# A change to a kernel

A Trainium2 kernel in raw Bass. Each change is traced through the code before it is run; then its result is given, and at the end why.

## The inputs

From the reference program:

~~~python
D_MODEL = 1024
BATCH = 1
SEQ = 256
DEPTH = 1
DEC_BATCH = 8
DEC_SEQ = 8
PAST_LEN = 2048
PAGE_SIZE = 128
HEAD_DIM = 64
MIX_WIDTH = D_MODEL
CONV_CH = MIX_WIDTH // 4
CONV_K = 31
NSA_HEADS = MIX_WIDTH // 2 // HEAD_DIM
NSA_KV_HEADS = max(1, NSA_HEADS // 4)
GQA_GROUP = NSA_HEADS // NSA_KV_HEADS
CMP_BLOCK = 64
SEL_BLOCK = 64
N_SEL = 16
WINDOW = 512
Q_BLOCK = 64
FORCE_SCORE = 1e4
RET_HEADS = MIX_WIDTH // 4 // HEAD_DIM
RET_CHUNK = 128
N_EXPERTS = 32
TOP_K = 4
D_FF = D_MODEL
SWIGLU_LIMIT = 7.0
SWIGLU_ALPHA = 1.702
MOE_BLOCK = 128
PLE_DIM = 256
DEEPNORM_ALPHA = (2 * DEPTH) ** 0.25
DEEPNORM_BETA = (8 * DEPTH) ** -0.25
LN_EPS = 1e-5
NEG_INF = -1e30
TINY = 1e-30
COL_CONV = 2 * CONV_CH
COL_Q = NSA_HEADS * HEAD_DIM
COL_KV = 6 * NSA_KV_HEADS * HEAD_DIM
COL_GATE = 3 * NSA_HEADS
COL_RET = 4 * RET_HEADS * HEAD_DIM
IN_COLS = COL_CONV + COL_Q + COL_KV + COL_GATE + COL_RET
kernel_name = 'hybrid_conv_nsa_retention_moe_decoder_step'
~~~

The reference program's inputs, by name, type and shape:

~~~text
x_prompt: float32 [1, 256, 1024]
x_sample: float32 [8, 8, 1024]
p_prompt: float32 [1, 1, 256, 256]
p_sample: float32 [1, 8, 8, 256]
cache_nsa_kv: float32 [1, 160, 128, 4, 2, 64]
cache_win_kv: float32 [1, 8, 512, 2, 2, 64]
state_ret: float32 [1, 8, 4, 64, 64]
state_conv: float32 [1, 8, 30, 256]
page_table: int32 [8, 16]
w_in: float32 [1, 1024, 2840]
w_out: float32 [1, 1024, 1024]
conv_w: float32 [1, 31, 256]
conv_b: float32 [1, 256]
conv_ln_g: float32 [1, 256]
conv_ln_b: float32 [1, 256]
ret_norm_g: float32 [1, 256]
ln1_g: float32 [1, 1024]
ln1_b: float32 [1, 1024]
w_router: float32 [1, 1024, 32]
b_router: float32 [1, 32]
w_up: float32 [1, 32, 1024, 2048]
b_up: float32 [1, 32, 2048]
w_down: float32 [1, 32, 1024, 1024]
b_down: float32 [1, 32, 1024]
w_ple: float32 [1, 256, 1024]
w_plg: float32 [1, 1024, 1024]
ln2_g: float32 [1, 1024]
ln2_b: float32 [1, 1024]
~~~

## The kernel

This version passes the check below. Parts that the changes do not touch are left out, as marked.

~~~python
import math
F = 4
D, NPR, NB, TS = 1024, 256, 8, 8
NSM = NB * TS
NT = NPR + NSM
KT = D // 128
HD, HEADS, KV, GQ = 64, 8, 2, 4
PAST, PAGE = 2048, 128
NPG = PAST // PAGE
WIN = 512
RH, CC, CK = 4, 256, 31
NE, TOPK, FF, PLE = 32, 4, 1024, 256
# ... lines 13 to 15 left out
HALF = CAP // 2
# ... lines 17 to 19 left out
MT = [128, 128, 64]
SPACED = [4 + 5 * k for k in range(6)]
TQ, TCK, TSK, TWK, TRQ, TRK, TA, TG, TCV, TSV, TWV, TGATE, TRV, TRG = 0, 4, 5, 6, 7, 9, 11, 13, 15, 16, 17, 18, 19, 21
NTILE = 23
def const_layout():
# ... lines 25 to 29 left out
    for group in (sizes, late):
        at = 0
# ... lines 32 to 39 left out
def constants():
# ... lines 41 to 54 left out
    b2, g, i, t = r // 64, r // 32 % 2, r // 8 % 4, r % 8
# ... lines 56 to 62 left out
    same = (q[None, :] // 8 == q[:, None] // 8) & (ds >= 0)
    put("dmask_s", np.stack([np.where(same, np.exp(lg[h] * np.maximum(ds, 0)), 0) for h in range(RH)], 1))
    hp = p // 64
# ... lines 66 to 93 left out
    dc = np.where(dc >= 0, dc, far)
    put("distcmp", np.stack([dc[:128], dc[128:]], 1))
    return early, retention
def jobs():
    out = [("proj", j) for j in range(NTILE)]
    out += [(w, m) for m in range(3) for w in ("rowsA", "rowsB", "rowsC", "rowsD")]
# ... lines 100 to 112 stand in the diff
            out += [("ps", (n + 1) // 4, (n + 1) % 4), ("ps", (n + 1) // 4, (n + 1) % 4 + 4)]
        if n >= 1:
            out += [("po", (n - 1) // 4, (n - 1) % 4)]
        if n < 8:
            out += [("ppt", n // 4, n % 4), ("ppt", n // 4, n % 4 + 4)]
    for c in range(3):
        out += [("att", c, 0), ("att", c, 1), ("ro", c, 0), ("ro", c, 1)]
        out += [("rS", c)] if c < 2 else []
        out += [("cv", c)]
    out += [("ri", 0), ("ri", 1), ("rS_s", 0), ("rS_s", 1)]
# ... lines 123 to 128 left out
def build(nc, A, O):
# ... lines 130 to 134 left out
    MUL, ADD, SUB, MAXOP = ALU.mult, ALU.add, ALU.subtract, ALU.max
    JOB = jobs()
    LAY, NCONST, NLATE, LATE = const_layout()
    TE, VE, SE, GE = nc.tensor, nc.vector, nc.scalar, nc.gpsimd
    ctx = ExitStack()
    with ctx:
        def sem(name):
            return ctx.enter_context(nc.semaphore(name))
        def many(name, n):
            return [sem(f"{name}{k}") for k in range(n)]
        SLOT = 2048
        YCOLS = 2 * D + 3 * 128
        SIZE = 52960 - 8 * SLOT - YCOLS
        early_part = ctx.enter_context(nc.sbuf_tensor("early", [128, 8 * SLOT], f32))
        y_part = ctx.enter_context(nc.sbuf_tensor("y_part", [128, YCOLS], f32))
# ... lines 150 to 157 left out
        psum = ctx.enter_context(nc.psum_tensor("psum", [128, 8, 512], f32))
# ... lines 159 to 167 left out
            def take(self, *dims):
                a = self.of[:, self.at:self.at + math.prod(dims)]
                self.at += math.prod(dims)
                assert self.at <= self.end, (dims, self.at, self.end)
                return split(a, dims)
# ... lines 173 to 180 left out
        sel_slot = [slots01[:, 0], slots01[:, 1], slots23[:, 0], slots23[:, 1], cmp_slot[:, 0], cmp_slot[:, 1],
# ... lines 182 to 189 left out
        uT = Cut(U0, C0).take(NTILE, NT)
# ... lines 191 to 196 left out
        er = Cut(0, YCOLS, y_part)
        kvR, gateR = er.take(3, 6, 128), er.take(3, 24)
        rvR, rgR, rkR = rc.take(3, 256), rc.take(3, 256), rc.take(3, 256)
        xT = Cut(M0, X0).take(KT, NT)
        mixT = Cut(M0, X0).take(KT, NT)
# ... lines 202 to 204 left out
        win = xc.take(4, 2, 512)
        PT = xc.take(22, 128)
        assert xc.at <= X0 + 3072 + 4096
        xc.at = X0 + 3072 + 4096
        convP, convS, convY = xc.take(2, CK - 1 + NPR), xc.take(2, NB, CK - 1 + TS), xc.take(2, NT)
        vecs = xc.take(3, CC)
        cm, vcr = xc.take(NB, 2, 32), xc.take(2, 128)
        pc2 = Cut(X0, X0 + 3072 + 4096)
        Sp, PTp = pc2.take(4, 2, 256), pc2.take(4, 4, 128)
        pcT, vcp = pc2.take(16, 128), pc2.take(128)
        pcs = pc2.take(16, 4)
        v_wide = Cut(X0, X0 + 2048).take(RH, NB, 64)
        sm = xc
        cmp_p = sm.take(2, 4)
        pcm, pgc, score, score2, score3 = sm.take(32), sm.take(32), sm.take(40), sm.take(40), sm.take(40)
        selb, st = sm.take(32), sm.take(32)
        gsig, gs, gtmp = sm.take(3, 24), sm.take(4, 3), split(PT[:, 0, 0:96], (4, 24))
        mx, nmx, sums, fac = sm.take(4), sm.take(4), sm.take(4), sm.take(4)
        t8a, t8b = sm.take(8), sm.take(8)
        mxp, nmxp, sump, facp = sm.take(4, 2), sm.take(4, 2), sm.take(4, 2), sm.take(4, 2)
        mc8, sc8 = sm.take(16), sm.take(16)
# ... lines 226 to 231 stand in the diff
        retR, convR, sig = ru.take(3, 256), ru.take(3, 256), ru.take(3, 256)
        conv_t = Cut(C0 - NPR, C0).take(NPR)
        assert ru.at <= C0 - NPR and su.at <= C0 - NPR
        acc = Cut(U0, C0).take(3, D)
        h = Cut(U0 + 3 * D, C0).take(3, D)
        ln = Cut(R0, M0).take(2, D)
# ... lines 238 to 279 left out
        bank_full, bank_free = many("bank_full", 8), many("bank_free", 8)
        const_in, late_in, x_in, ids_in = sem("const_in"), sem("late_in"), sem("x_in"), sem("ids_in")
        w_in_here, cmp_here, sel_here = many("w_in_here", 4), many("cmp_here", 2), many("sel_here", NB)
        batch_means = sem("batch_means")
        conv_in, vec_in, wout_in, plg_in, ple_in = sem("conv_in"), sem("vec_in"), sem("wout_in"), sem("plg_in"), sem("ple_in")
        sin_in, xrow_in, ln1_in, ln2_in, moe_in = sem("sin_in"), sem("xrow_in"), sem("ln1_in"), sem("ln2_in"), sem("moe_in")
        vnew_in = sem("vnew_in")
        conv_e, conv_ready = sem("conv_e"), sem("conv_ready")
# ... lines 288 to 294 stand in the diff
        ret_e, ret_done, convn_in, conv_sig, mix_ready = sem("ret_e"), sem("ret_done"), sem("convn_in"), sem("conv_sig"), sem("mix_ready")
        states_ready = sem("states_ready")
        h_ready, top_ready, top_exp, sig_e = sem("h_ready"), sem("top_ready"), sem("top_exp"), sem("sig_e")
        mask_ready, G_ready, items_ready, rank_ready = sem("mask_ready"), sem("G_ready"), sem("items_ready"), sem("rank_ready")
        w_here, up_used, down_used = many("w_here", 12), sem("up_used"), sem("down_used")
        h_stored, slots_clear, entries_in, flat_ready = sem("h_stored"), sem("slots_clear"), sem("entries_in"), sem("flat_ready")
        slots_full, xg_clear, xg_here = sem("slots_full"), sem("xg_clear"), sem("xg_here")
        x_turned, x_ready = sem("x_turned"), sem("x_ready")
        hu_ready, hu_turned, turned_read, g_ready, e_ready, act_ready = sem("hu_ready"), sem("hu_turned"), sem("turned_read"), sem("g_ready"), sem("e_ready"), sem("act_ready")
        gates_ready = sem("gates_ready")
        listed_ready = sem("listed_ready")
        slots_here, low_ready, out_full, out_read = sem("slots_here"), sem("low_ready"), sem("out_full"), sem("out_read")
        wo_shifted = sem("wo_shifted")
        sum_ready, square_ready, var2_ready, std2_ready, y_mean = sem("sum_ready"), sem("square_ready"), sem("var2_ready"), sem("std2_ready"), sem("y_mean")
        y_stored, var_ready, std_ready = sem("y_stored"), sem("var_ready"), sem("std_ready")
        y_ready, y_out = sem("y_ready"), sem("y_out")
        rows_out, states_out, wincopy_out, conv_out = sem("rows_out"), sem("states_out"), sem("wincopy_out"), sem("conv_out")
        dve_step, act_step, pool_step, dve_loop, dve_tail = sem("dve_step"), sem("act_step"), sem("pool_step"), sem("dve_loop"), sem("dve_tail")
        def bank(job):
            return JOB[job] % 8
        def ps(job):
            return psum[:, bank(job), :]
        def full(eng, job):
            eng.wait_ge(bank_full[bank(job)], JOB[job] // 8 + 1)
        def freed(eng, job):
            eng.wait_ge(bank_free[bank(job)], JOB[job] // 8 + 1)
        def open_bank(pe, job):
            if JOB[job] >= 8:
                pe.wait_ge(bank_free[bank(job)], JOB[job] // 8)
        def steps(eng, s, start=0):
            n = [0]
            def seen(ins):
                n[0] += 1
                ins.then_inc(s, 1)
                eng.wait_ge(s, start + n[0])
# ... lines 330 to 347 left out
        def window_load(eng, b):
            eng.dma_start(win[:, b % 4], A["windows"][b]).then_inc(sel_here[b], 16)
        @block.sync
        def _(sp):
# ... lines 352 to 364 left out
            sp.wait_ge(batch_means, NB)
# ... lines 366 to 389 left out
            def load_up(e, k):
                src = up[e, k] if isinstance(e, int) else up[bass.ds(e, 1), k].rearrange("e p n -> (e p) n")
                sp.dma_start(chunk_in[k], src).then_inc(w_here[k], 16)
            def load_down(e, c):
                dst = chunk_in[8 + c].rearrange("p (a n) -> p a n", a=2)
                src = down[e, c] if isinstance(e, int) else down[bass.ds(e, 1), c].rearrange("e p a n -> (e p) a n")
                sp.dma_start(dst, src).then_inc(w_here[8 + c], 16)
# ... lines 397 to 449 left out
        def _(pe):
            def mm(out, lhsT, rhs, start, stop):
                return TE.matmul(out, lhsT, rhs, start=start, stop=stop, skip_group_check=True)
            def turn(out, in_):
                return TE.transpose(out, in_, ident[0:in_.shape[0], 0:in_.shape[0]])
            def close(ins, job):
                ins.then_inc(bank_full[bank(job)], 1)
            def tok(m):
                return slice(m * 128, m * 128 + MT[m])
# ... lines 459 to 484 left out
            half = [slice(b2 * 64, b2 * 64 + 64) for b2 in range(2)]
# ... lines 486 to 503 left out
            def sample_scores(p):
                for c in range(6):
                    job = ("sw", p, c)
                    open_bank(pe, job)
                    for b2 in range(2):
                        b = 2 * p + b2
                        pe.wait_ge(sel_here[b], 16 * (NPG + 1))
                        if c == 0:
                            last = mm(ps(job)[half[b2], :], Qbd[:, b], win[:, b % 4, 0], True, True)
                        elif c == 1:
                            mm(ps(job)[half[b2], 0:64], Qbd[:, b], uT[:, TWK, NPR:NT], True, True)
                            last = mm(ps(job)[half[b2], 64:128], Qbd[:, b], uT[:, TSK, NPR:NT], True, True)
                        else:
# ... lines 517 to 531 stand in the diff
            sample_values(0)
            for p in range(4):
# ... lines 534 to 540 stand in the diff
                    else:
                        turn(ps(job)[:, 0:128], S[:, 2560:2688])
# ... lines 543 to 548 stand in the diff
                open_bank(pe, ("o", p))
                freed(pe, ("vc", p))
# ... lines 551 to 575 stand in the diff
                    open_bank(pe, job)
                    gp = slice(g * 64, g * 64 + 64)
                    for i in range(4):
# ... lines 579 to 585 stand in the diff
                    job = ("pct", qi, g)
                    open_bank(pe, job)
                    for k in range(4):
                        last = turn(ps(job)[0:4, k * 128:k * 128 + 128], pcs[:, 8 * qi + 4 * g + k])
                    close(last, job)
            def prompt_turn(n):
                qi, i = n // 4, n % 4
                for g in range(2):
                    m = 2 * n + g
                    job = ("ppt", qi, i + 4 * g)
                    open_bank(pe, job)
                    pe.wait_ge(p_scaled, m + 1)
                    for b2 in range(2):
                        for k in range(qi + 1):
                            c = (b2 * (qi + 1) + k) * 128
                            last = turn(ps(job)[:, c:c + 128], Sp[:, m % 4, b2, k * 128:k * 128 + 128])
                    close(last, job)
            def prompt_output(n):
                qi, i = n // 4, n % 4
# ... lines 605 to 618 stand in the diff
            for qi in range(2):
                for g in range(2):
                    freed(pe, ("pct", qi, g))
# ... lines 622 to 628 stand in the diff
                    prompt_turn(n)
            def head(hh):
                return slice((hh % 2) * 64, (hh % 2) * 64 + 64)
# ... lines 632 to 643 stand in the diff
                if c == 2:
# ... lines 645 to 659 stand in the diff
                    pe.wait_ge(kd_ready, c + 1)
                    for hh in range(RH):
                        last = mm(ps(job)[head(hh), (hh // 2) * 64:(hh // 2) * 64 + 64], kd[:, hh * 64:hh * 64 + 64],
                                  rvR[:, c, hh * 64:hh * 64 + 64], True, True)
                    close(last, job)
                if c == 0:
                    pe.wait_ge(pool_step, CONV_STEPS)
                job = ("cv", c)
                open_bank(pe, job)
                for k in range(2):
# ... lines 670 to 682 stand in the diff
                for hh in (2 * hp, 2 * hp + 1):
                    last = mm(ps(job)[head(hh), :], kd[0:64, hh * 64:hh * 64 + 64], v_wide[0:64, hh], True, True)
                close(last, job)
            pe.wait_ge(ple_in, 32)
            for m in range(3):
                for c in range(2):
                    job = ("ple", m, c)
                    open_bank(pe, job)
                    for k in range(2):
                        last = mm(ps(job)[0:MT[m], :], pT[:, k, tok(m)], w_ple[:, k, c * 512:c * 512 + 512], k == 0, k == 1)
                    close(last, job)
            for m in range(3):
                job = ("mx", m)
                open_bank(pe, job)
                pe.wait_ge(mix_ready, m + 1)
                for k in range(4):
                    src = (convR if k < 2 else retR)[0:MT[m], m, (k % 2) * 128:(k % 2) * 128 + 128]
                    last = turn(ps(job)[:, k * 128:k * 128 + MT[m]], src)
# ... lines 701 to 707 stand in the diff
            def mixed_out(m):
                freed(pe, ("mx", m))
                if m == 2:
                    job = ("wo", m, 0)
                    open_bank(pe, job)
                    for k in range(KT):
                        for c in range(2):
                            last = mm(ps(job)[half[c], :], mixT[:, k, tok(m)], w_out[:, k, c * 512:c * 512 + 512], k == 0, k == KT - 1)
                    close(last, job)
                    return
                for c in range(2):
                    job = ("wo", m, c)
                    open_bank(pe, job)
# ... lines 721 to 783 left out
            for m in range(3):
                for c in range(2):
                    job, at = ("bd", m, c), NE * ((2 * m + c) % 3)
# ... lines 787 to 844 left out
            def item(i, begin, end):
# ... lines 846 to 869 left out
                pe.wait_ge(x_ready, i + (1 if end == NE else 2))
# ... lines 871 to 929 left out
        def _(act):
            seen = steps(act, act_step)
            def root(n, v):
                act.wait_ge(var_ready, n + 1)
                SE.activation(v, v, ACT.Sqrt).then_inc(std_ready, 1)
            def take(job, *pairs):
                full(act, job)
                for dst, src in pairs:
                    last = SE.activation(dst, src, ACT.Copy)
                last.then_inc(bank_free[bank(job)], 1)
# ... lines 940 to 948 left out
            for j in range(NTILE):
                full(act, ("proj", j))
                scale = 0.125 if j in (TQ, TQ + 1, TQ + 2, TQ + 3, TRK, TRK + 1) else 1.0
                SE.activation(uT[:, j], ps(("proj", j))[:, 0:NT], ACT.Copy, scale=scale).then_inc(bank_free[bank(("proj", j))], 1)
# ... lines 953 to 956 left out
            SE.activation(uT[:, TG:TG + 2], uT[:, TG:TG + 2], ACT.Sigmoid).then_inc(conv_e, 1)
            for m in range(3):
                M = MT[m]
                b = ps(("rowsB", m))
                take(("rowsB", m), (kvR[0:M, m, 4:6], b[0:M, 0:256].rearrange("p (a b) -> p a b", a=2)),
                     (gateR[0:M, m], b[0:M, 256:280]))
                freed(act, ("rowsB", m))
                SE.activation(gsig[0:M, m], gateR[0:M, m], ACT.Sigmoid).then_inc(gsig_ready, 1)
                take(("rowsD", m), (rkR[0:M, m], ps(("rowsD", m))[0:M, 0:256]))
            freed(act, ("rowsA", 2))
            full(act, ("rowsD", 2))
            act.wait_ge(conv_ready, 1)
            act.dma_start(Vnew[0:64], kvR[0:64, 2, 5]).then_inc(vnew_in, 16)
            act.dma_start(Vnew[64:128], kvR[0:64, 2, 3]).then_inc(vnew_in, 16)
            def exp_s(p, n):
                a, b = ((0, 576), (576, 2688))[n]
# ... lines 973 to 989 stand in the diff
                for q in (0, 2, 4):
                    take(("pt", p, q), (PT[:, 4 * q:4 * q + 4], ps(("pt", p, q)).rearrange("p (a b) -> p a b", a=4)))
            full(act, ("o", 3))
            take(("pcv",), (vcp[0:4], ps(("pcv",))[0:4, 0:128]))
            act.wait_ge(pc_max, 1)
            SE.activation(pcs, pcs, ACT.Exp).then_inc(pc_exp, 1)
            def soften(m):
                Kq = 128 * (m // 8 + 1)
                for b2 in range(2):
                    act.wait_ge(p_max, 2 * m + b2 + 1)
                    SE.activation(Sp[:, m % 4, b2, 0:Kq], Sp[:, m % 4, b2, 0:Kq], ACT.Exp, bias=nmxp[:, m % 4, b2:b2 + 1],
                                  accum_out=sump[:, m % 4, b2:b2 + 1]).then_inc(p_exp, 1)
            def scale_p(m):
                act.wait_ge(p_fac, m + 1)
                Kq = 128 * (m // 8 + 1)
# ... lines 1005 to 1021 left out
            SE.activation(sig[:, 0:2], rgR[:, 0:2], ACT.Sigmoid).then_inc(ret_e, 1)
            SE.activation(sig[0:64, 2], rgR[0:64, 2], ACT.Sigmoid).then_inc(ret_e, 1)
# ... lines 1024 to 1027 left out
            for m in range(3):
# ... lines 1029 to 1031 left out
                SE.activation(sig[0:M, m], convR[0:M, m], ACT.Sigmoid).then_inc(conv_sig, 1)
# ... lines 1033 to 1047 left out
            SE.activation(sg[0:64, 0:512], ps(("wo", 2, 0))[64:128], ACT.Copy).then_inc(wo_shifted, 1)
# ... lines 1049 to 1053 left out
            for m in range(3):
                M = MT[m]
                act.wait_ge(top_ready, m + 1)
                SE.activation(g4[0:M, m], top8[0:M, m, 0:4], ACT.Exp, bias=neg_top[0:M, m:m + 1], accum_out=gsum[0:M, m:m + 1]).then_inc(top_exp, 1)
            def squash_gate(m):
                M = MT[m]
                for c in range(2):
# ... lines 1061 to 1064 left out
                    SE.activation(sg[0:M, 0:512], ps(job)[0:M], ACT.Sigmoid).then_inc(bank_free[bank(job)], 1)
            def rows_copy(i):
                act.wait_ge(x_turned, i + 1)
                SE.activation(x_sb.rearrange("p (a k) n -> p a (k n)", a=2), psum[:, 6:8, :], ACT.Copy).then_inc(x_ready, 1)
            def last_squash():
# ... lines 1070 to 1073 left out
                SE.activation(sg[0:64, 512:D], ps(job)[64:128], ACT.Sigmoid).then_inc(bank_free[bank(job)], 1)
# ... lines 1075 to 1081 left out
            def hidden_copy(i, many_slots):
                with act.If(many_slots > 0):
                    act.wait_ge(up_used, i * 8 + 8)
                    SE.activation(hidden.rearrange("p g (b n) -> p (g b) n", b=2), psum[:, 0:4, :], ACT.Copy).then_inc(hu_ready, 1)
                with act.If(many_slots < 1):
                    act.wait_ge(up_used, i * 8 + 8)
                    SE.activation(hidden[:, 0].rearrange("p (b n) -> p b n", b=2), psum[:, 0:2, :], ACT.Copy).then_inc(hu_ready, 1)
# ... lines 1089 to 1098 left out
            def squash(i, many_slots):
                with act.If(many_slots > 0):
                    act.wait_ge(g_ready, i + 1)
                    SE.activation(act_sb, gg, ACT.Sigmoid, scale=SALPHA).then_inc(e_ready, 1)
                with act.If(many_slots < 1):
                    act.wait_ge(g_ready, i + 1)
                    SE.activation(act_sb[:, :, 0:HALF], gg[:, :, 0:HALF], ACT.Sigmoid, scale=SALPHA).then_inc(e_ready, 1)
# ... lines 1106 to 1127 left out
            def statistics():
                for m in range(3):
# ... lines 1130 to 1132 left out
                    SE.activation(spare, acc[0:M, m], ACT.Copy, scale=-1.0 / D, accum_out=mean).then_inc(y_mean, 1)
                    act.wait_ge(y_mean, m + 1)
                    SE.activation(spare, acc[0:M, m], ACT.Square, bias=mean, accum_out=y_sq[0:M, m:m + 1]).then_inc(square_ready, 1)
                    act.wait_ge(var2_ready, m + 1)
                    SE.activation(y_std[0:M, m:m + 1], y_sq[0:M, m:m + 1], ACT.Sqrt).then_inc(std2_ready, 1)
# ... lines 1138 to 1148 left out
        def _(dve):
            seen = steps(dve, dve_step)
            def take(job, *pairs):
                full(dve, job)
                for dst, src in pairs:
                    last = VE.tensor_copy(dst, src)
                last.then_inc(bank_free[bank(job)], 1)
                freed(dve, job)
# ... lines 1157 to 1187 left out
            VE.tensor_tensor(convP[:, :, CK - 1:], uT[:, TA:TA + 2, 0:NPR], uT[:, TG:TG + 2, 0:NPR], MUL)
            for k in range(2):
                last = VE.tensor_tensor(convS[:, k, :, CK - 1:], uT[:, TA + k, NPR:NT].rearrange("p (b t) -> p b t", t=TS),
                                        uT[:, TG + k, NPR:NT].rearrange("p (b t) -> p b t", t=TS), MUL)
            last.then_inc(conv_ready, 1)
            for m in range(3):
                M = MT[m]
                a, c = ps(("rowsA", m)), ps(("rowsC", m))
                take(("rowsA", m), (kvR[0:M, m, 0:4], a[0:M].rearrange("p (a b) -> p a b", a=4)))
                take(("rowsC", m), (rvR[0:M, m], c[0:M, 0:256]), (rgR[0:M, m], c[0:M, 256:512]))
            for kind, t in enumerate((TCK, TCV)):
                seen(VE.tensor_reduce(cmp_p[:, kind], uT[:, t, 0:NPR].rearrange("p (n s) -> p n s", s=64), AX, ADD))
            VE.tensor_scalar(cmp_p, cmp_p, 1.0 / 64, None, MUL).then_inc(pmean_ready, 1)
            full(dve, ("rowsD", 2))
            seen(VE.memset(Qbd, 0.0))
            for g in range(2):
                gp = slice(g * 64, g * 64 + 64)
                last = VE.tensor_copy(Qbd[gp, :, g * 32:g * 32 + 32].rearrange("p b (i t) -> p b i t", t=TS),
                                      uT[gp, TQ:TQ + 4, NPR:NT].rearrange("p i (b t) -> p b i t", t=TS))
                if g == 0:
                    seen(last)
            last.then_inc(qbd_ready, 1)
            full(dve, ("gates",))
            VE.tensor_tensor(gtmp, ps(("gates",))[:, 0:96].rearrange("p (a b) -> p a b", a=4),
                             const("headmask").unsqueeze(1).to_broadcast([128, 4, 24]), MUL).then_inc(bank_free[bank(("gates",))], 1)
            freed(dve, ("gates",))
            for p in range(4):
                last = VE.tensor_reduce(gs[:, p], gtmp[:, p].rearrange("p (h c) -> p c h", c=3), AX, ADD)
            seen(last)
            def add_bias(p):
                if p:
                    full(dve, ("pt", p - 1, 5))
                for c in range(6):
# ... lines 1221 to 1226 left out
                    else:
                        at = 640 + 512 * (c - 2)
                        last = VE.scalar_tensor_tensor(out=S[:, at:at + 512], in0=ps(job), scalar=const("chunkbase")[:, c - 2:c - 1],
                                                       in1=const("tabsel"), op0=ADD, op1=ADD)
                    last.then_inc(bank_free[bank(job)], 1)
                    if c == 1:
                        freed(dve, job)
                        seen(VE.tensor_reduce(mx[:, 1:2], S[:, 0:576], AX, MAXOP))
                        VE.tensor_scalar(nmx[:, 1:2], mx[:, 1:2], -1.0, None, MUL).then_inc(s_max, 1)
                freed(dve, ("sw", p, 5))
            def compressed(p):
                job = ("sc", p)
                full(dve, job)
                VE.tensor_tensor(st, ps(job)[:, 0:32], const("tabcmp"), ADD).then_inc(bank_free[bank(job)], 1)
# ... lines 1241 to 1247 left out
                VE.tensor_scalar(pcm, st, fac[:, 0:1], None, MUL).then_inc(pcm_ready, 1)
                dve.wait_ge(pcm_ready, p + 1)
                VE.tensor_scalar(pgc, pcm, gs[:, p, 0:1], None, MUL).then_inc(pgc_ready, 1)
            def select(p):
                job = ("imp", p)
                full(dve, job)
                VE.tensor_copy(score[:, 1:31], ps(job)[:, 1:31]).then_inc(bank_free[bank(job)], 1)
# ... lines 1255 to 1258 left out
                seen(VE.match_replace(score3, t8b, score2, -2.0))
                seen(VE.tensor_scalar(selb, score3[:, 0:32], -2.0, -NEG, ALU.is_equal, MUL))
                seen(VE.tensor_scalar(selb, selb, -NEG, None, SUB))
                blocks = S[:, 640:2688].rearrange("p (n s) -> p n s", s=64)
                seen(VE.tensor_tensor(blocks, blocks, selb.unsqueeze(2).to_broadcast([128, 32, 64]), ADD))
                seen(VE.tensor_reduce(mx[:, 2:3], S[:, 576:2688], AX, MAXOP))
# ... lines 1265 to 1300 stand in the diff
                job = ("ps", qi, hh)
                full(dve, job)
                dist = const("distp")[:, 0:128] if qi == 0 else const("distp")[:, 128:384]
                if n >= 4:
                    m = n - 4
                    full(dve, ("ppt", m // 8, (m % 8) // 2 + 4 * (m % 2)))
                VE.scalar_tensor_tensor(out=Sp[:, n % 4, :, 0:Kq], in0=dist.unsqueeze(1).to_broadcast([128, 2, Kq]),
                                        scalar=NSLOPE[hh], in1=ps(job).rearrange("p (a b) -> p a b", a=2)[:, :, 0:Kq],
                                        op0=MUL, op1=ADD).then_inc(bank_free[bank(job)], 1)
                freed(dve, job)
                seen(VE.tensor_reduce(mxp[:, n % 4], Sp[:, n % 4, :, 0:Kq], AX, MAXOP))
                VE.tensor_scalar(nmxp[:, n % 4], mxp[:, n % 4], -1.0, None, MUL).then_inc(p_max, 2)
            def prompt_factor(n):
                qi, hh = n // 8, (n % 8) // 2 + 4 * (n % 2)
# ... lines 1315 to 1318 left out
                VE.tensor_tensor(f, f, gsig[:, qi, 3 * hh + 1:3 * hh + 3], MUL).then_inc(p_fac, 1)
            dve.wait_ge(late_in, 16)
            for qi in range(2):
                for g in range(2):
# ... lines 1323 to 1327 left out
                    last.then_inc(bank_free[bank(job)], 1)
# ... lines 1329 to 1363 left out
            def weigh(c, decay):
                M = MT[c]
                for z in range(2):
                    job = ("att", c, z)
                    full(dve, job)
                    VE.tensor_tensor(attT[0:M, z::2, 0:M], ps(job)[0:M].rearrange("p (h e) -> p h e", h=RH)[:, z::2, 0:M],
                                     decay[0:M, z::2], MUL).then_inc(bank_free[bank(job)], 1)
# ... lines 1371 to 1382 left out
            for c in range(2):
# ... lines 1384 to 1387 left out
                if c:
                    full(dve, ("ro", 0, 1))
                    VE.tensor_tensor(q_dec, uT[:, TRQ:TRQ + 2, 128:256], const("qdec", 2, 128), MUL).then_inc(qd_ready, 1)
# ... lines 1391 to 1395 left out
                else:
# ... lines 1397 to 1400 left out
                    last.then_inc(bank_free[bank(job)], 1)
# ... lines 1402 to 1415 left out
            for z in range(2):
# ... lines 1417 to 1419 left out
                VE.tensor_tensor(o, o, heads(ps(job)[0:64, 0:256])[:, z::2], ADD).then_inc(bank_free[bank(job)], 1)
                freed(dve, job)
            dve.wait_ge(sin_in, 16)
            for hp in range(2):
                job = ("rS_s", hp)
                full(dve, job)
                VE.scalar_tensor_tensor(out=s_in[:, hp], in0=s_in[:, hp], scalar=const("cdec_s")[:, hp:hp + 1],
                                        in1=ps(job).rearrange("p (b e) -> p b e", b=NB), op0=MUL, op1=ADD)\
                    .then_inc(bank_free[bank(job)], 1)
# ... lines 1429 to 1464 left out
            for m in range(3):
                M = MT[m]
                a, t = acc[0:M, m], h[0:M, m]
                for c in range(2):
# ... lines 1469 to 1479 left out
                    last.then_inc(bank_free[bank(job)], 1)
# ... lines 1481 to 1493 left out
            def choose(m):
                M, job = MT[m], ("router", m)
                full(dve, job)
                VE.tensor_tensor(lg[0:M], ps(job)[0:M, 0:NE], br[0:M, 0], ADD).then_inc(bank_free[bank(job)], 1)
# ... lines 1498 to 1506 left out
            def place(m):
                M, job = MT[m], ("rank", m)
                full(dve, job)
                VE.tensor_tensor(weighted[0:M, m], onehot[0:M, m], ps(job)[0:M, 0:NE].unsqueeze(1).to_broadcast([M, TOPK, NE]), MUL)\
                    .then_inc(bank_free[bank(job)], 1)
                freed(dve, job)
                at = rank[0:M, m]
# ... lines 1514 to 1526 left out
            def gated_embedding(m):
                M = MT[m]
                for c in range(2):
                    cols = slice(c * 512, c * 512 + 512)
                    freed(dve, ("plg", m, c))
                    freed(dve, ("ple", m, c))
                    VE.tensor_tensor(acc[0:M, m, cols], sg[0:M, 0:512], ple[m][0:M, cols], MUL).then_inc(sig_e, 1)
# ... lines 1534 to 1549 left out
            VE.tensor_reduce(r1[:, 3:4], ps(job)[:, 0:NE], AX, MAXOP).then_inc(bank_free[bank(job)], 1)
# ... lines 1551 to 1570 left out
            def list_round(n, spare):
                turn = slice(n * NE, (n + 1) * NE)
# ... lines 1573 to 1589 left out
            VE.memset(r1[:, 6:7], 0.0).then_inc(bank_free[bank(("GT",))], 1)
# ... lines 1591 to 1596 left out
            def add_bias_rows(m):
                M = MT[m]
                for c in range(2):
# ... lines 1600 to 1602 left out
                    if m < 2:
                        VE.tensor_tensor(a, a, ps(job)[0:M], ADD).then_inc(bank_free[bank(job)], 1)
                    else:
                        VE.scalar_tensor_tensor(out=a, in0=h[0:M, m, c * 512:c * 512 + 512], scalar=ALPHA, in1=ps(job)[0:M],
                                                op0=MUL, op1=ADD).then_inc(bank_free[bank(job)], 1)
# ... lines 1608 to 1625 left out
            def hidden_rows(i, e, many_slots):
                bias = bup[:, bass.ds(e, 1)].rearrange("p a (s j) -> p (a s) j", s=2)
                turned = psum[:, 6:8, :].rearrange("p a (j n) -> p (a j) n", n=128)
                def take_group(g, count):
                    cols = slice(g * HALF, (g + 1) * HALF)
# ... lines 1631 to 1634 left out
                def rows(n):
# ... lines 1636 to 1652 left out
            def low_rows(i, e, many_slots, first):
                def group(g):
                    return VE.tensor_tensor(to_token[:, g], token_iota, slot_token[:, g, bass.ds(i, 1)].to_broadcast([128, NT]), ALU.is_equal)
                def begin():
# ... lines 1657 to 1730 left out
        def _(pool):
# ... lines 1732 to 1752 left out
            pool.dma_start(O["conv_p"], convP[:, :, NPR:NPR + CK - 1]).then_inc(conv_out, 16)
# ... lines 1754 to 1759 left out
            for m in range(2):
                pool.dma_start(O["nsa_p"][m * 128:m * 128 + 128], kvR[:, m, 0:4]).then_inc(rows_out, 16)
                pool.dma_start(O["win_p"][m * 128:m * 128 + 128], kvR[:, m, 4:6]).then_inc(rows_out, 16)
            pool.dma_start(O["nsa_s"], kvR[0:64, 2, 0:4]).then_inc(rows_out, 16)
            for b in range(NB):
                rows = kvR[b * TS:(b + 1) * TS, 2, 4:6].rearrange("p a b -> p (a b)")
                pool.dma_start(O["win_s"][b, WIN - TS:WIN], rows).then_inc(rows_out, 16)
# ... lines 1767 to 1812 left out
def lay_out(x):
# ... lines 1814 to 1816 left out
    rows = np.concatenate([a["x_prompt"].reshape(NPR, D), a["x_sample"].reshape(NSM, D)])
    pr = np.concatenate([a["p_prompt"].reshape(NPR, PLE), a["p_sample"].reshape(NSM, PLE)])
    w = a["w_in"][0]
    at = {}
    o = 0
    for name, n in (("a", 256), ("g", 256), ("q", 512), ("kv", 768), ("gate", 24), ("rq", 256), ("rk", 256), ("rv", 256), ("rg", 256)):
        at[name] = w[:, o:o + n]
# ... lines 1824 to 1826 left out
    cols = [q[:, :, i].reshape(D, 128) for i in range(4)] + [kv[:, 0], kv[:, 2], kv[:, 4]]
    cols += [at["rq"], at["rk"], at["a"], at["g"], kv[:, 1], kv[:, 3], kv[:, 5], at["gate"], np.zeros((D, 104), w.dtype), at["rv"], at["rg"]]
    cols = np.concatenate(cols, 1)
# ... lines 1830 to 1838 left out
    att = wo[256:768].reshape(KV, GQ, HD, D).transpose(1, 0, 2, 3).reshape(512, D)
# ... lines 1840 to 1886 left out
~~~

## The check

Each version is built for the chip and then run in the instruction-level simulator with its race detector on. The run must end, and the outputs must be finite and agree with the reference within bounds. A version can fail by a data race, a semaphore race, a deadlock, NaN or inf, wrong values, a read of memory that it has not written, or a refusal by the build. The simulator fills memory that was never written with NaN and refuses most reads of bytes that still belong to an earlier tile. The race detector takes semaphore waits and drains, with what follows from them, as order. Queue order serves between TensorE's matmuls and transposes, except in the row-tile case below; on another engine it does not order a compute instruction's write after an earlier compute instruction's read, whatever the distance. It also counts as data races, when nothing orders them, two engines on one PSUM bank and 32-partition quadrant, reads included; two matmuls from different row tiles of one tiling mode into one bank and quadrant; and two Pool instructions in which different Q7 cores both read or both write the same 16 partitions, the cores being counted from each operand's start partition. A wait on an engine's compute instruction covers its earlier compute instructions. Most reads of SBUF or PSUM bytes last written under another tensor's name are refused, padding included.

## Change 1, to the kernel above

~~~diff
--- before.py
+++ after.py
@@ -100,13 +100,13 @@
     out += [("gates",)]
     out += [("sw", 0, c) for c in range(6)] + [("sc", 0), ("imp", 0), ("vc", 0)]
     for p in range(4):
-        out += [("pt", p, q) for q in range(6)]
+        out += [("pt", p, 0)] + ([("oT", p - 1)] if p else []) + [("pt", p, q) for q in range(1, 6)]
         if p < 3:
             out += [("sw", p + 1, c) for c in range(6)] + [("sc", p + 1)]
         out += [("o", p)]
         if p < 3:
             out += [("imp", p + 1), ("vc", p + 1)]
-    out += [("pcv",)] + [("pc", qi, g) for qi in range(2) for g in range(2)]
+    out += [("oT", 3), ("pcv",)] + [("pc", qi, g) for qi in range(2) for g in range(2)]
     out += [("ps", 0, 0), ("ps", 0, 4)] + [("pct", qi, g) for qi in range(2) for g in range(2)]
     for n in range(9):
         if n < 7:
@@ -226,6 +226,7 @@
         stats, mv, rstd = er.take(4, 6), er.take(4, 2), er.take(4)
         su = Cut(U0 + 11 * NT, C0)
         S, Qbd, Vnew = su.take(2688), su.take(NB, 64), su.take(128)
+        o_rows, fac_pair = su.take(128), su.take(4, 2)
         ru = Cut(U0 + 11 * NT, C0)
         attT, q_dec, kd = ru.take(RH, 128), ru.take(2, 128), ru.take(256)
         S1, S2 = ru.take(2, 64), ru.take(2, 64)
@@ -288,7 +289,7 @@
         gsig_ready, qbd_ready = sem("gsig_ready"), sem("qbd_ready")
         means_ready, cmp_max, cmp_exp, pcm_ready = sem("means_ready"), sem("cmp_max"), sem("cmp_exp"), sem("pcm_ready")
         pgc_ready = sem("pgc_ready")
-        s_max, s_exp, s_fac, s_scaled = sem("s_max"), sem("s_exp"), sem("s_fac"), sem("s_scaled")
+        s_max, s_exp = sem("s_max"), sem("s_exp")
         pmean_ready, pc_max, pc_exp, pc_ready = sem("pmean_ready"), sem("pc_max"), sem("pc_exp"), sem("pc_ready")
         p_max, p_exp, p_fac, p_scaled = sem("p_max"), sem("p_exp"), sem("p_fac"), sem("p_scaled")
         kd_ready, qd_ready, rets_ready = sem("kd_ready"), sem("qd_ready"), sem("rets_ready")
@@ -517,15 +518,26 @@
                             q = 4 * (c - 2)
                             last = mm(ps(job)[half[b2], :], Qbd[:, b], sel_slot[b][:, q:q + 4, 0], True, True)
                     close(last, job)
-            def sample_output(p, b2):
-                job, cols, b = ("o", p), half[b2], 2 * p + b2
-                out = ps(job)[:, cols]
-                mm(out, vcr[0:32, b2], PT[0:32, 21, cols], True, False)
-                for t in range(21):
-                    v = (win[:, b % 4, 1, t * 128:t * 128 + 128] if t < 4 else
-                         Vnew if t == 4 else sel_slot[b][:, t - 5, 1])
-                    last = mm(out, v, PT[:, t, cols], False, t == 20)
+            def sample_output(p, values, at):
+                for n, (v, rows, t) in enumerate(values):
+                    for b2 in range(2):
+                        mm(ps(("o", p))[half[b2], at * 128:at * 128 + 128], PT[rows, t, half[b2]], v(b2), n == 0, n == len(values) - 1)
+            def part_of_output(p, values, begin, end):
+                for n in range(begin, end):
+                    v, rows, t = values[n]
+                    for b2 in range(2):
+                        last = mm(ps(("o", p))[half[b2], 128:256], PT[rows, t, half[b2]], v(b2), n == 0, n == len(values) - 1)
                 return last
+            def window_values(p):
+                old = [(lambda b2, t=t: win[:, (2 * p + b2) % 4, 1, t * 128:t * 128 + 128], slice(0, 128), t) for t in range(4)]
+                return old + [(lambda b2: Vnew[0:64], slice(0, 64), 4)]
+            def chosen_values(p):
+                old = [(lambda b2, t=t: sel_slot[2 * p + b2][:, t - 5, 1], slice(0, 128), t) for t in range(5, 21)]
+                return [(lambda b2: Vnew[64:128], slice(64, 128), 4)] + old
+            def turn_output(p):
+                freed(pe, ("o", p))
+                open_bank(pe, ("oT", p))
+                close(turn(ps(("oT", p))[:, 0:128], o_rows), ("oT", p))
             sample_scores(0)
             sample_cmp(0)
             sample_importance(0)
@@ -534,7 +546,7 @@
                 for q in range(6):
                     job = ("pt", p, q)
                     open_bank(pe, job)
-                    pe.wait_ge(s_scaled, 2 * p + (1 if q == 0 else 2))
+                    pe.wait_ge(s_exp, 2 * p + (1 if q == 0 else 2))
                     if q < 5:
                         for k in range(4):
                             last = turn(ps(job)[:, k * 128:k * 128 + 128], S[:, (4 * q + k) * 128:(4 * q + k) * 128 + 128])
@@ -543,6 +555,8 @@
                         pe.wait_ge(pgc_ready, p + 1)
                         last = turn(ps(job)[0:32, 128:256], pgc)
                     close(last, job)
+                    if p and q == 0:
+                        turn_output(p - 1)
                 if p < 3:
                     sample_scores(p + 1)
                     sample_cmp(p + 1)
@@ -551,25 +565,33 @@
                 pe.wait_ge(vnew_in, 32)
                 for q in range(6):
                     freed(pe, ("pt", p, q))
-                sample_output(p, 0)
+                sample_output(p, window_values(p), 0)
+                sample_output(p, [(lambda b2: vcr[0:32, b2], slice(0, 32), 21)], 2)
+                chosen = chosen_values(p)
                 if p < 3:
+                    part_of_output(p, chosen, 0, 8)
                     sample_importance(p + 1)
-                close(sample_output(p, 1), ("o", p))
-                if p < 3:
+                    close(part_of_output(p, chosen, 8, 17), ("o", p))
                     sample_values(p + 1)
+                else:
+                    close(part_of_output(p, chosen, 0, 17), ("o", p))
+            turn_output(3)
             job = ("pcv",)
             open_bank(pe, job)
             pe.wait_ge(pmean_ready, 1)
             close(turn(ps(job)[0:4, 0:128], cmp_p[:, 1]), job)
-            def prompt_scores(qi, hh):
-                i, g = hh % 4, hh // 4
-                gp = slice(g * 64, g * 64 + 64)
+            def prompt_scores(qi, i):
                 Kq = 128 * (qi + 1)
-                job = ("ps", qi, hh)
-                open_bank(pe, job)
-                q = uT[gp, TQ + i, qi * 128:qi * 128 + 128]
-                mm(ps(job)[:, 0:Kq], q, uT[gp, TSK, 0:Kq], True, True)
-                close(mm(ps(job)[:, 256:256 + Kq], q, uT[gp, TWK, 0:Kq], True, True), job)
+                tokens = slice(qi * 128, qi * 128 + 128)
+                pair = [("ps", qi, i), ("ps", qi, i + 4)]
+                for job in pair:
+                    open_bank(pe, job)
+                for b2, t in enumerate((TSK, TWK)):
+                    for g in range(2):
+                        gp = slice(g * 64, g * 64 + 64)
+                        last = mm(ps(pair[g])[:, 256 * b2:256 * b2 + Kq], uT[gp, TQ + i, tokens], uT[gp, t, 0:Kq], True, True)
+                        if b2:
+                            close(last, pair[g])
             for qi in range(2):
                 for g in range(2):
                     job = ("pc", qi, g)
@@ -579,7 +601,6 @@
                         last = mm(ps(job)[:, 4 * i:4 * i + 4], uT[gp, TQ + i, qi * 128:qi * 128 + 128], cmp_p[gp, 0], True, True)
                     close(last, job)
             prompt_scores(0, 0)
-            prompt_scores(0, 4)
             pe.wait_ge(pc_ready, 1)
             for qi in range(2):
                 for g in range(2):
@@ -605,14 +626,14 @@
                 job = ("po", qi, i)
                 open_bank(pe, job)
                 for g in range(2):
-                    m = 2 * n + g
-                    gp = slice(g * 64, g * 64 + 64)
                     freed(pe, ("ppt", qi, i + 4 * g))
-                    out = ps(job)[gp, 0:128]
-                    mm(out, vcp[0:4, gp], pcT[0:4, 8 * qi + i + 4 * g], True, False)
-                    for b2 in range(2):
-                        for k in range(qi + 1):
-                            last = mm(out, kvR[:, k, 3 + 2 * b2, gp], PTp[:, m % 4, b2 * (qi + 1) + k], False,
+                out = [ps(job)[g * 64:g * 64 + 64, 0:128] for g in range(2)]
+                for g in range(2):
+                    mm(out[g], vcp[0:4, g * 64:g * 64 + 64], pcT[0:4, 8 * qi + i + 4 * g], True, False)
+                for b2 in range(2):
+                    for k in range(qi + 1):
+                        for g in range(2):
+                            last = mm(out[g], kvR[:, k, 3 + 2 * b2, g * 64:g * 64 + 64], PTp[:, (2 * n + g) % 4, b2 * (qi + 1) + k], False,
                                       b2 == 1 and k == qi)
                 close(last, job)
             freed(pe, ("pcv",))
@@ -622,7 +643,6 @@
             for n in range(9):
                 if n < 7:
                     prompt_scores((n + 1) // 4, (n + 1) % 4)
-                    prompt_scores((n + 1) // 4, (n + 1) % 4 + 4)
                 if n >= 1:
                     prompt_output(n - 1)
                 if n < 8:
@@ -632,12 +652,13 @@
             for c in range(3):
                 M = MT[c]
                 for z in range(2):
-                    job = ("att", c, z)
-                    open_bank(pe, job)
-                    for hh in (z, z + 2):
-                        last = mm(ps(job)[0:M, hh * 128:hh * 128 + M], uT[head(hh), TRK + hh // 2, tok(c)],
-                                  uT[head(hh), TRQ + hh // 2, tok(c)], True, True)
-                    close(last, job)
+                    open_bank(pe, ("att", c, z))
+                for hh in range(RH):
+                    job = ("att", c, hh % 2)
+                    last = mm(ps(job)[0:M, hh * 128:hh * 128 + M], uT[head(hh), TRK + hh // 2, tok(c)],
+                              uT[head(hh), TRQ + hh // 2, tok(c)], True, True)
+                    if hh >= 2:
+                        close(last, job)
                 if c == 1:
                     freed(pe, ("rS", 0))
                     pe.wait_ge(qd_ready, 1)
@@ -645,15 +666,20 @@
                     pe.wait_ge(rets_ready, 1)
                     pe.wait_ge(sin_in, 16)
                 for z in range(2):
-                    job = ("ro", c, z)
-                    open_bank(pe, job)
+                    open_bank(pe, ("ro", c, z))
                     freed(pe, ("att", c, z))
-                    for hh in (z, z + 2):
-                        out = ps(job)[0:M, hh * 64:hh * 64 + 64]
-                        last = mm(out, attT[0:M, hh, 0:M], rvR[0:M, c, hh * 64:hh * 64 + 64], True, c != 1)
-                        if c == 1:
-                            last = mm(out, q_dec[head(hh), hh // 2], S1[head(hh), hh // 2], False, True)
-                    close(last, job)
+                for hp in range(2):
+                    for z in range(2):
+                        hh = 2 * hp + z
+                        last = mm(ps(("ro", c, z))[0:M, hh * 64:hh * 64 + 64], attT[0:M, hh, 0:M], rvR[0:M, c, hh * 64:hh * 64 + 64], True, c != 1)
+                        if hp and c != 1:
+                            close(last, ("ro", c, z))
+                    if c == 1:
+                        for z in range(2):
+                            hh = 2 * hp + z
+                            last = mm(ps(("ro", c, z))[0:M, hh * 64:hh * 64 + 64], q_dec[head(hh), hh // 2], S1[head(hh), hh // 2], False, True)
+                            if hp:
+                                close(last, ("ro", c, z))
                 if c < 2:
                     job = ("rS", c)
                     open_bank(pe, job)
@@ -670,13 +696,15 @@
                     last = turn(ps(job)[0:MT[c], k * 128:k * 128 + 128], convY[:, k, tok(c)])
                 close(last, job)
             for z in range(2):
-                job = ("ri", z)
-                open_bank(pe, job)
-                for hh in (z, z + 2):
-                    for b in range(NB):
+                open_bank(pe, ("ri", z))
+            for hp in range(2):
+                for b in range(NB):
+                    for z in range(2):
+                        job, hh = ("ri", z), 2 * hp + z
                         last = mm(ps(job)[0:64, hh * 64:hh * 64 + 64], q_wide[head(hh), hh // 2, b],
                                   s_in[head(hh), hh // 2, b], b == 0, b == NB - 1)
-                close(last, job)
+                        if hp and b == NB - 1:
+                            close(last, job)
             for hp in range(2):
                 job = ("rS_s", hp)
                 open_bank(pe, job)
@@ -701,7 +729,7 @@
                 close(last, job)
             pe.wait_ge(wout_in, 16)
             for p in range(4):
-                freed(pe, ("o", p))
+                freed(pe, ("oT", p))
             for qi in range(2):
                 for i in range(4):
                     freed(pe, ("po", qi, i))
@@ -973,17 +1001,11 @@
                 act.wait_ge(s_max, 2 * p + n + 1)
                 SE.activation(S[:, a:b], S[:, a:b], ACT.Exp, bias=nmx[:, n + 1:n + 2],
                               accum_out=sums[:, n + 1:n + 2]).then_inc(s_exp, 1)
-            def scale_s(p, n):
-                a, b = ((0, 576), (576, 2688))[n]
-                act.wait_ge(s_fac, 2 * p + n + 1)
-                SE.activation(S[:, a:b], S[:, a:b], ACT.Copy, scale=fac[:, n + 1:n + 2]).then_inc(s_scaled, 1)
             for p in range(4):
                 exp_s(p, 0)
                 act.wait_ge(cmp_max, p + 1)
                 SE.activation(st, st, ACT.Exp, bias=nmx[:, 0:1], accum_out=sums[:, 0:1]).then_inc(cmp_exp, 1)
-                scale_s(p, 0)
                 exp_s(p, 1)
-                scale_s(p, 1)
                 if p:
                     full(act, ("o", p - 1))
                 take(("vc", p), (vcr[0:32], ps(("vc", p))[0:32, 0:256].rearrange("p (a b) -> p a b", a=2)))
@@ -1265,36 +1287,45 @@
                 VE.tensor_scalar(nmx[:, 2:3], mx[:, 2:3], -1.0, None, MUL).then_inc(s_max, 1)
             def factor(p, n):
                 dve.wait_ge(s_exp, 2 * p + n + 1)
-                f = fac[:, n + 1:n + 2]
+                f = fac_pair[:, p, n:n + 1]
                 seen(VE.tensor_scalar(f, sums[:, n + 1:n + 2], TINY, None, MAXOP))
                 seen(VE.reciprocal(f, f))
-                VE.tensor_scalar(f, f, gs[:, p, 2 - n:3 - n], None, MUL).then_inc(s_fac, 1)
+                seen(VE.tensor_scalar(f, f, gs[:, p, 2 - n:3 - n], None, MUL))
+            def combine_output(p):
+                job = ("o", p)
+                full(dve, job)
+                seen(VE.tensor_scalar(o_rows, ps(job)[:, 0:128], fac_pair[:, p, 0:1], None, MUL))
+                seen(VE.scalar_tensor_tensor(out=o_rows, in0=ps(job)[:, 128:256], scalar=fac_pair[:, p, 1:2], in1=o_rows, op0=MUL, op1=ADD))
+                VE.tensor_tensor(o_rows, ps(job)[:, 256:384], o_rows, ADD).then_inc(bank_free[bank(job)], 1)
+            def take_output(p):
+                src = ps(("oT", p))[:, 0:128].rearrange("p (b g i t) -> p b g i t", b=2, g=2, i=4)
+                cols = slice(NPR + 16 * p, NPR + 16 * p + 16)
+                full(dve, ("oT", p))
+                for g in range(2):
+                    gp = slice(g * 64, g * 64 + 64)
+                    last = VE.tensor_copy(mixT[gp, 2:6, cols].rearrange("p i (b t) -> p i b t", b=2),
+                                          src[gp, :, g].rearrange("p b i t -> p i b t"))
+                last.then_inc(bank_free[bank(("oT", p))], 1)
             add_bias(0)
             compressed(0)
             select(0)
             cache_means(6)
             for p in range(4):
-                factor(p, 1)
                 if p == 0:
                     cache_means(7)
                 if p:
-                    full(dve, ("o", p - 1))
+                    take_output(p - 1)
                 for q in (1, 3):
                     take(("pt", p, q), (PT[:, 4 * q:4 * q + 4], ps(("pt", p, q)).rearrange("p (a b) -> p a b", a=4)))
                 b = ps(("pt", p, 5))
                 take(("pt", p, 5), (PT[:, 20], b[:, 0:128]), (PT[0:32, 21], b[0:32, 128:256]))
+                factor(p, 1)
                 if p < 3:
                     add_bias(p + 1)
                     compressed(p + 1)
                     select(p + 1)
-                src = ps(("o", p))[:, 0:128].rearrange("p (b g i t) -> p b g i t", b=2, g=2, i=4)
-                cols = slice(NPR + 16 * p, NPR + 16 * p + 16)
-                full(dve, ("o", p))
-                for g in range(2):
-                    gp = slice(g * 64, g * 64 + 64)
-                    last = VE.tensor_copy(mixT[gp, 2:6, cols].rearrange("p i (b t) -> p i b t", b=2),
-                                          src[gp, :, g].rearrange("p b i t -> p i b t"))
-                last.then_inc(bank_free[bank(("o", p))], 1)
+                combine_output(p)
+            take_output(3)
             def prompt_scores(n):
                 qi, hh = n // 8, (n % 8) // 2 + 4 * (n % 2)
                 Kq = 128 * (qi + 1)
~~~

### Trace

1. Inventory in diff order.
- `jobs()`: adds `("oT", p-1)` after `pt(p,0)` and `("oT",3)` before `pcv`, so banks of later jobs shift.
- `su` gains `o_rows` (128) and `fac_pair` (8).
- `s_fac` and `s_scaled` are dropped.
- PE sample output: `PT` becomes stationary, values become moving, and three column groups share bank `o(p)`. `turn_output` transposes `o_rows`.
- PE transposes of `S` wait on `s_exp`. `chosen` is split 0–8 and 8–17 around the importance.
- `prompt_scores`, `prompt_output`, `att`, `ro`, `ri` interleave row or column tiles.
- The mix stage waits on `oT` in place of `o`.
- ACT loses `scale_s`. DVE gains `combine_output` and `take_output`; `factor(p,1)` moves later.

2. Job numbering. Can a PE open wait on something that needs PE to go further? For p=1 the list runs `sw(1,0..5), sc1, o0, imp1, vc1, pt10, oT0, pt11..15, sw20..`. Eight back: pt10→sw12, oT0→sw13, pt11→sw14, pt12→sw15, pt13→sc1, pt14→o0, pt15→imp1, sw20→vc1, sw21→pt10, sw22→oT0, o1→pt15. pt14→o0 is met, since `turn_output(0)` has already executed `freed(pe, ("o", p))`. sw22 needs `take_output(0)`, the first DVE action of iteration 1, which needs only oT0. No cycle.

3. The sample loop across engines. DVE iteration 0: `cache_means(7)`, takes of pt(0,1),(0,3),(0,5), `factor(0,1)`, `add_bias(1)`, `compressed(1)`, `select(1)`, then `combine_output(0)`. `select(1)` needs imp(1), which PE issues after chosen 0–8, before closing o(0). Then o(0) closes, DVE combines, PE does pt10 (s_exp ≥ 3: ACT `exp_s(1,0)` after `add_bias(1)`), then `turn_output(0)`. DVE iteration 1 waits for oT0, already on its way. At p=3, `part_of_output(p, chosen, 0, 17)` closes o(3), combine follows, `turn_output(3)`, then `take_output(3)`. It runs through.

4. Is `S` ready for the transposes? q=0 reads columns 0:512 and waits 2p+1, the exponential of 0:576. q≥1 waits 2p+2, covering 576:2688. `add_bias(p+1)` rewrites `S` after `full(dve, ("pt", p - 1, 5))`, with its p one higher. Covered.

5. `sums`, `nmx` and `fac_pair`. `factor(p,1)` is on DVE before `add_bias(p+1)`, and every instruction in it is passed to `seen`, so its read of `sums` is complete before the `s_max` that releases the next `exp_s`. The call `factor(p,0)` is in lines left out; the earlier `scale_s(p,0)` waited on an increment that only `factor` made, so a call exists. It now fills `fac_pair[:, p, 0:1]`, and DVE waits for its step.

6. Are the values right? Row of `S` is b2*64+g*32+i*8+t. Output rows `half[b2]` are those same rows, so a per-partition factor applies. `PT[:,4]` holds columns 512:640: partitions 0:64 the window's new keys (TWK), 64:128 the selected ones (TSK). `Vnew[0:64]` is `kvR[...,5]`, `[64:128]` is `kvR[...,3]`; `prompt_output` uses 3+2*b2 with TSK first, which agrees. Gates: n=0 takes index 2, n=1 index 1, and `pgc` has index 0 already. Columns 0:128, 128:256, 256:384 match the three terms in `combine_output`. The transpose gives [d, row], the layout that `take_output` slices as the old code did.

7. PSUM flags in o(p). The Trainium skill's PSUM page says a first matmul clears the bits of the whole bank on its quadrants, not the data. The window group ends before the compressed group starts, which ends before the chosen group starts; b2=0 and 1 sit in separate quadrants. Chosen n=8..16 resumes after importance in another bank, and nothing starts in this bank meanwhile. Sums survive.

8. Row tiles in o(p). Window ends with `Vnew[0:64]`, K=64, M=64: row tile 0. Chosen begins with `Vnew[64:128]`, K=64, M=64: row tile 64, same bank, same quadrants, one tiling mode. Is anything between? PE issues window n=4 (b2=0,1), then `vcr[0:32, b2]` with K=32 (b2=0,1), then chosen n=0. The check counts two row tiles of one tiling mode, and lets queue order serve otherwise. The K=32 pair is another mode: queue order holds from the window's last matmul to it (both from row 0), and from it to chosen n=0 as matmuls of differing modes. By that chain the two 64-row matmuls are ordered. The chain depends on a mode change counting as order; the Trainium skill does not say so outright, but states that matmuls start and complete in program order. This stays the main doubt.

9. The interleaved parts, by row tile. `prompt_scores`: row tile g goes to bank `pair[g]` only. `att`: head parity picks both row tile and bank. `ri`: same with z. `ro` at c=1: full-height `attT`, then row tile z in bank z. `prompt_output`: K=4 and K=128, output halves in different quadrants. No bank sees two row tiles of one tiling mode. Accumulation: `ri` completes hp=0 in a bank before hp=1 starts; `ro` likewise; `prompt_output` starts one group per half.

10. Opens moved earlier. `ps` second at n: eight back is ppt(n-2), first, already waited for by `prompt_output(n-2)` in iteration n-1. At n=0 it is pc(1,1), before `pc_ready`; at n=1 pct(0,1), freed beforehand. ps(0,4)→o(3), waited for in `turn_output(3)`. att(1,1)→po7; att(2,1)→cv(0); ri(1)→rS(1): earlier jobs whose takers are partly left out. No printed line makes them need the later job.

11. `o_rows` and `fac_pair` legality, space and neighbours. `su` totals 2688+512+128+128+8=3464 from U0+3520, ending at 6984; `uT` alone takes 7360, so C0-NPR is at least 7104. Fits. Bytes fall on uT tiles 21–22, read only for rowsC as far as printed; DVE waited on rowsD(2). Later, `sig` may cover them: ACT writes it after `pcv`, which PE closes after `turn_output(3)`. Each combine instruction has one PSUM input, and in-place steps are separated by `seen`; the last increments `bank_free`, after which PE reads. `combine_output(p+1)` rewrites `o_rows` after `take_output(p)` waited for oT(p).

12. `PT`, `vcr`, and `win` reuse. DVE takes into `PT` come after full oT(p-1), later than o(p-1); ACT still waits `full(act, ("o", p - 1))`. The SP waits that refill `win` are left out; o(p) still closes after all reads.

13. Weighing. Deadlock, arithmetic, PSUM bits and reuse close on printed lines. The riskiest new access is chosen's `Vnew[64:128]` matmul into the bank and quadrants just written from row tile 0; the `vcr[0:32, b2]` matmuls issued between close it by a mode change. A pass is forecast, with a data race there as the alternative.

Verdict before the run: it passes the check (chance of passing: 69 in 100).

### Result

The version failed with a data race.

~~~text
PsumBankConflict: PSUM bank conflict (core 0): PE WRITE(psum) and the earlier PE WRITE(psum) both use PSUM bank 2, partitions 0-31, and nothing orders them: the earlier instruction is PE instruction #293 and engine PE is only synchronized with PE instructions through #268. PSUM collision: two Tensor Engine matmuls from different row tiles (stationary operands at SBUF partitions 0 and 64, tiling mode 64x64) write the same PSUM bank quadrant (partitions 0-63 and 0-63) without ordering. The PE array runs different row tiles of one tiling mode concurrently; on trn2 this is NRT error 1004 (PSUM_COLLISION) at 4 or more fp32 columns per matmul and silently wrong sums at 1-2 columns.
Prior Instruction I-2166 :  PE Matmult out=[dt.float32@psum_set+1024:[[4096, 64], [1, 128]]] in=[dt.float32@arena_set+14912:[[34144, 64], [1, 128]], dt.float32@arena_set+27792:[[34144, 64], [1, 64]]] start_tensor_calc=False stop_tensor_calc=True tile_size=(64, 64) tile_position=(0, 0) 
Current Instruction I-2170 :  PE Matmult out=[dt.float32@psum_set+1152:[[4096, 64], [1, 128]]] in=[dt.float32@arena_set+2200128:[[34144, 64], [1, 128]], dt.float32@arena_set+2213008:[[34144, 64], [1, 64]]] start_tensor_calc=True stop_tensor_calc=False tile_size=(64, 64) tile_position=(64, 0) 
~~~

## Trying a fix

Step 8 found this pair. I-2166 is window n=4 with `Vnew[0:64]`, tile_position (0, 0); I-2170 is chosen n=0 with `Vnew[64:128]`, (64, 0). PE instruction #293 is not covered through #268. The K=32 pair gives no order; PE must wait on the window group's completion.

~~~diff
--- before.py
+++ after.py
@@ -290,5 +290,5 @@
         means_ready, cmp_max, cmp_exp, pcm_ready = sem("means_ready"), sem("cmp_max"), sem("cmp_exp"), sem("pcm_ready")
         pgc_ready = sem("pgc_ready")
-        s_max, s_exp = sem("s_max"), sem("s_exp")
+        s_max, s_exp, window_summed = sem("s_max"), sem("s_exp"), sem("window_summed")
         pmean_ready, pc_max, pc_exp, pc_ready = sem("pmean_ready"), sem("pc_max"), sem("pc_exp"), sem("pc_ready")
         p_max, p_exp, p_fac, p_scaled = sem("p_max"), sem("p_exp"), sem("p_fac"), sem("p_scaled")
@@ -522,5 +522,6 @@
                 for n, (v, rows, t) in enumerate(values):
                     for b2 in range(2):
-                        mm(ps(("o", p))[half[b2], at * 128:at * 128 + 128], PT[rows, t, half[b2]], v(b2), n == 0, n == len(values) - 1)
+                        last = mm(ps(("o", p))[half[b2], at * 128:at * 128 + 128], PT[rows, t, half[b2]], v(b2), n == 0, n == len(values) - 1)
+                return last
             def part_of_output(p, values, begin, end):
                 for n in range(begin, end):
@@ -566,6 +567,7 @@
                 for q in range(6):
                     freed(pe, ("pt", p, q))
-                sample_output(p, window_values(p), 0)
+                sample_output(p, window_values(p), 0).then_inc(window_summed, 1)
                 sample_output(p, [(lambda b2: vcr[0:32, b2], slice(0, 32), 21)], 2)
+                pe.wait_ge(window_summed, p + 1)
                 chosen = chosen_values(p)
                 if p < 3:
~~~

The increment sits on the window group's last matmul, so the wait covers both column halves before any `Vnew[64:128]` matmul. PE has already issued the producer, so no deadlock arises, and each later increment follows the previous wait. One semaphore is added where the change dropped two. The other interleaved parts keep one row tile of each tiling mode per bank. The remaining risk is a second fault in code past this point, which the first run never reached. Chance of passing: 83 in 100.

The patched version passed the check.

The run confirms that a wait on the window group's last matmul, placed after the `vcr` pair, removes the conflict and brings no deadlock or wrong values; the patched version was not run on a chip. The patch cures the fault. No other printed place needs the same mend.

## Why change 1 failed

The rule that decides is in the Trainium skill's PSUM page and in the check: matmuls from different row tiles of one tiling mode may not use one bank and quadrant at the same time, and software has to order them. Queue order does not serve there.

Before the change, `mm(out, v, PT[:, t, cols], False, t == 20)` took `Vnew` at full height, so job `o(p)` had no row tile of 64 rows, and its only partial-height matmul was the K=32 one with `vcr`.

The PSUM page measured error 1004, or silently wrong sums, for such pairs. Whether this pair overlaps despite the three matmuls between was not run.

The trace in hindsight. Step 8 found the exact pair and then cleared it: "By that chain the two 64-row matmuls are ordered." It took the K=32 matmuls of `vcr[0:32, b2]` as a link because they are in another mode. The check says that queue order serves between TensorE's matmuls and transposes, "except in the row-tile case below", and the run did not accept the link. The program-order statement cannot serve as order either: the PSUM page leaves synchronization of different row tiles to software, and the Trainium skill's TensorE page shows matmuls of different row tiles running concurrently. The printed `slice(0, 64)`, `slice(64, 128)` and the lack of any wait between the three groups settled it. Step 13 repeats the false link when it says that the `vcr[0:32, b2]` matmuls "close it by a mode change".

Step 11 also misplaces the new buffers: `o_rows` and `fac_pair` span U0+6848 to U0+6984, wholly inside tile 21 (6720 to 7040), not tiles 21–22.

To carry over. When a change puts several matmuls into one PSUM bank and quadrant, list each one's stationary start partition, K and M. Two row tiles of one tiling mode there need a wait or an explicit drain between them; intervening matmuls of another mode did not count as order.
